# A change to a kernel

A Trainium2 kernel in Tile. Each change is traced through the code before it is run; then its result is given, and at the end why.

## The inputs

From the reference program:

~~~python
D_MODEL = 1024
BATCH = 1
SEQ = 1024
DEPTH = 1
RET_HEADS = 4
RET_DK = 256
RET_DV = 512
RET_CHUNK = 128
RET_QK_W = RET_HEADS * RET_DK
RET_V_W = RET_HEADS * RET_DV
ATT_GROUPS = ((128, 1), (512, 4), (2048, 16))
N_ATT_GROUPS = len(ATT_GROUPS)
ATT_HEADS_PER_GROUP = 4
ATT_HEAD_DIM = 128
ATT_GROUP_W = ATT_HEADS_PER_GROUP * ATT_HEAD_DIM
N_ATT_HEADS = N_ATT_GROUPS * ATT_HEADS_PER_GROUP
REL_BUCKETS = 32
REL_MAX_DIST = 2048
D_FF = 4 * D_MODEL
N_BRANCHES = 2
RMS_EPS = 1e-6
GN_EPS = 1e-5
ROPE_BASE = 10000.0
IN_SIZES = ([RET_QK_W, RET_QK_W, RET_V_W, RET_V_W]
            + [ATT_GROUP_W] * (3 * N_ATT_GROUPS)
            + [D_MODEL] * N_BRANCHES)
IN_COLS = sum(IN_SIZES)
IN_OFFSETS = [sum(IN_SIZES[:i + 1]) for i in range(len(IN_SIZES) - 1)]
kernel_name = "hybrid_retention_dilated_attn_block"
_drawn_inputs = setup_inputs
def setup_inputs(seed: int = 0) -> dict:
    key = jax.random.key(seed)
    ks = jax.random.split(key, 18)
    nrm = jax.random.normal
    f32 = jnp.float32
    return {
        "x": nrm(ks[0], (BATCH, SEQ, D_MODEL), f32),
        "c": nrm(ks[1], (BATCH, D_MODEL), f32),
        "w_ada": nrm(ks[2], (DEPTH, D_MODEL, 6 * D_MODEL), f32) * D_MODEL ** -0.5,
        "b_ada": nrm(ks[3], (DEPTH, 6 * D_MODEL), f32) * 0.02,
        "norm1_g": 1.0 + 0.02 * nrm(ks[4], (DEPTH, D_MODEL), f32),
        "w_in": nrm(ks[5], (DEPTH, D_MODEL, IN_COLS), f32) * D_MODEL ** -0.5,
        "rel_bias": nrm(ks[6], (REL_BUCKETS, N_ATT_HEADS), f32) * 0.5,
        "ret_gn_g": 1.0 + 0.02 * nrm(ks[7], (DEPTH, RET_V_W), f32),
        "ret_gn_b": 0.02 * nrm(ks[8], (DEPTH, RET_V_W), f32),
        "w_ret_out": nrm(ks[9], (DEPTH, RET_V_W, D_MODEL), f32) * RET_V_W ** -0.5,
        "w_att_out": nrm(ks[10], (DEPTH, ATT_GROUP_W, D_MODEL), f32) * ATT_GROUP_W ** -0.5,
        "w_o": nrm(ks[11], (DEPTH, D_MODEL, D_MODEL), f32) * D_MODEL ** -0.5,
        "norm2_g": 1.0 + 0.02 * nrm(ks[12], (DEPTH, D_MODEL), f32),
        "w_ff1": nrm(ks[13], (DEPTH, D_MODEL, D_FF), f32) * D_MODEL ** -0.5,
        "w_ff2": nrm(ks[14], (DEPTH, D_FF, D_MODEL), f32) * D_FF ** -0.5,
        "norm_f_g": 1.0 + 0.02 * nrm(ks[15], (D_MODEL,), f32),
    }
def setup_inputs(seed=0):
    import zlib
    import numpy as np
    out = dict(_drawn_inputs(seed))
    spreads = {}
    factors = {'norm1_g': 5.291,
     'ret_gn_g': 21.418,
     'ret_gn_b': 21.525,
     'norm2_g': 13.749,
     'norm_f_g': 21.063,
     'rel_bias': 14.762}
    for name, (base, spread) in spreads.items():
        noise = np.random.default_rng([zlib.crc32(name.encode()), seed]).standard_normal(out[name].shape)
        drawn = base * np.exp(spread * noise) if base else spread * noise
        out[name] = __import__('jax').numpy.asarray(drawn.astype(out[name].dtype))
    for name, factor in factors.items():
        out[name] = (out[name] * factor).astype(out[name].dtype)
    return out
~~~

## The kernel

This version passes the check below. Parts that the changes do not touch are left out, as marked.

~~~python
import math
from contextlib import ExitStack
import numpy as np
import concourse.bass as bass
import concourse.tile as tile
from concourse import mybir
from concourse._compat import with_exitstack
F32 = mybir.dt.float32
F32R = mybir.dt.float32r
AF = mybir.ActivationFunctionType
ALU = mybir.AluOpType
AX = mybir.AxisListType
P = 128
D = 1024
S = 1024
NK = D // P
H = 4
C = 128
NC = S // C
DV = 512
DFF = 4096
# ... lines 22 to 31 left out
CS_ONE = 140
CS_MH = 141
CS_W = 149
VC_N1 = 0
VC_N2 = 8
VC_NF = 16
VC_BADA = 24
VC_GNG = 72
VC_GNB = 88
VC_W = 104
class Steps:
# ... lines 43 to 48 stand in the diff
        nc = self.nc
        flat = [ld for loads, _, _ in self.steps for ld in loads]
        raws = {}
        state = {"issued": 0, "used": 0, "hold": len(flat)}
        def issue(hold=None):
            state["hold"] = hold or state["hold"]
            while state["issued"] < min(state["hold"], state["used"] + self.depth):
                i = state["issued"]
                raw = self.pool.tile([P, 1024], F32, tag="raw", name=f"raw{i}")
                src = flat[i][0]
                nc.sync.dma_start(raw if len(src.shape) == 2 else raw.rearrange("p (a b) -> p a b", a=src.shape[1]), src)
                raws[i] = raw
                state["issued"] += 1
        results = [[] for _ in self.steps]
        def weights_of(s):
            return sum(getattr(p, "weight", False) for _, p in self.steps[s][0])
        def prepare(s, room, only=False):
            if s >= len(self.steps):
                return
            loads = self.steps[s][0]
            while len(results[s]) < len(loads):
                prep = loads[len(results[s])][1]
                if getattr(prep, "weight", False):
                    if room == 0:
                        return
# ... lines 74 to 83 stand in the diff
            args = [r for r in results[s] if r is not None]
            if manual:
                body(lambda room=3 - mine: prepare(s + 1, room), *args)
            else:
                room = 3 - max(mine, 1)
                for t in (s + 1, s + 2):
                    if t < len(self.steps) and room > 0:
                        done = sum(getattr(p, "weight", False) for _, p in self.steps[t][0][:len(results[t])])
                        prepare(t, room - done, t == s + 2)
                        room -= weights_of(t)
                        if len(results[t]) < len(self.steps[t][0]):
                            break
                body(*args)
@with_exitstack
def block_kernel(ctx, tc, io, stop=None, dbg=None):
    nc = tc.nc
    ctx.enter_context(tc.manual_schedule())
    def fv(t):
        return t.bitcast(F32)
    dram = ctx.enter_context(tc.tile_pool(name="dram", bufs=1, space=bass.MemoryType.DRAM))
    cst = ctx.enter_context(tc.tile_pool(name="cst", bufs=1))
    wraw = ctx.enter_context(tc.tile_pool(name="wraw", bufs=3))
    whl = ctx.enter_context(tc.tile_pool(name="whl", bufs=3))
    psum = ctx.enter_context(tc.tile_pool(name="psum", bufs=2, space=bass.MemoryType.PSUM))
    def ps_mm(name):
        return psum.tile([P, 2, 512], F32, tag="mm", bufs=2, name=name)
    def ps_s(name, shape=(P, 512)):
        return psum.tile(list(shape), F32, tag="s", bufs=4, name=name)
    vec = cst.tile([P, VC_W], F32, name="vec")
    ct = cst.tile([P, CS_W], F32, name="ct")
# ... lines 114 to 119 stand in the diff
    SH1, SC1, G1, SH2, SC2, G2 = (8 * i for i in range(6))
    steps = Steps(nc, wraw, 3)
    def split_w(raw):
        hi = whl.tile([P, 1024], F32R, tag="wh", name=raw.name + "h")
        lo = whl.tile([P, 1024], F32R, tag="wl", name=raw.name + "l")
        nc.scalar.copy(hi, raw)
        nc.vector.tensor_sub(lo, raw, fv(hi))
        return hi, lo
    split_w.weight = True
    def mm3(outs, w, xs, first, last):
        wh, wl = w
        for o, (xh, xl) in zip(outs, xs):
            nc.tensor.matmul(o, wl, xh, start=first, stop=False)
        for o, (xh, xl) in zip(outs, xs):
            nc.tensor.matmul(o, wh, xl, start=False, stop=False)
        for o, (xh, xl) in zip(outs, xs):
            nc.tensor.matmul(o, wh, xh, start=False, stop=last)
    def wk(w, k):
        return w[0][:, k * P:(k + 1) * P], w[1][:, k * P:(k + 1) * P]
    r0 = ExitStack()
    right0 = r0.enter_context(tc.tile_pool(name="right0", bufs=1, side="right"))
    cb = right0.tile([P, 1024], F32, name="cb")
    hpool_ctx = ExitStack()
    hpool = hpool_ctx.enter_context(tc.tile_pool(name="hpool", bufs=1))
    hh = [hpool.tile([P, S], F32R, name=f"hh{k}") for k in range(NK)]
    hl = [hpool.tile([P, S], F32R, name=f"hl{k}") for k in range(NK)]
    def halves(h, l):
        return [(h[:, :512], l[:, :512]), (h[:, 512:], l[:, 512:])]
    hx = [halves(hh[k], hl[k]) for k in range(NK)]
    decay = right0.tile([P, H * C], F32, name="decay")
    cs = right0.tile([P, 2, S], F32, name="cossin")
    st_ctx = ExitStack()
    spool = st_ctx.enter_context(tc.tile_pool(name="spool", bufs=1))
    xt = [spool.tile([P, S], F32, name=f"xt{k}") for k in range(NK)]
    rb1 = spool.tile([P, S], F32, name="rb1")
    bias_d = [[dram.tile([P, 384], F32, name=f"biasd{g}_{a}") for a in range(4)] for g in range(3)]
    early = []
    def early_mod():
        i = len(early)
        if i < 16:
            t = spool.tile([P, 1024], F32, tag="em", bufs=9, name=f"em{i}")
            nc.sync.dma_start(t, io["w_ada"][(SC1, SH1)[i % 2] + i // 2])
            early.append(t)
    def rstd_rows(acc, name, pool):
        nb = acc.shape[1] // P
        ss = ps_s(name + "ss")
        for b in range(nb):
            nc.tensor.matmul(ss[:, b:b + 1], acc[:, b * P:(b + 1) * P], ones, start=True, stop=True)
        rs = pool.tile([P, 8], F32, tag="rs", bufs=2, name=name + "rs")
        nc.vector.tensor_scalar(rs[:, :nb], ss[:, :nb], 1.0 / D, RMS_EPS, op0=ALU.mult, op1=ALU.add)
        nc.gpsimd.tensor_tensor(rs[:, :nb], rs[:, :nb], mhalf[:, :nb], op=ALU.pow)
        return rs
    def rstd_bcast(rs, b0, nb, name):
        rb = ps_s(name + "rb")
        for b in range(nb):
            nc.tensor.matmul(rb[:, b * P:(b + 1) * P], rs[:, b0 + b:b0 + b + 1].to_broadcast([P, P]),
                             ident, start=True, stop=True)
        return rb[:, :nb * P]
    bs1 = spool.tile([P, NK], F32, name="bs1")
    rel = spool.tile([P, 12], F32, name="rel")
    onehot = spool.tile([P, 3 * 384], F32, name="onehot")
    rows = spool.tile([P, 12, 384], F32, name="rows")
    crow = spool.tile([P, S], F32, tag="sq", bufs=2, name="crow")[:1]
# ... lines 183 to 190 stand in the diff
        nc.gpsimd.memset(onehot, 0.0)
        nc.sync.dma_start(crow, io["c"])
        nc.sync.dma_start(rel[:32], io["rel_bias"])
        for k in range(NK):
            nc.sync.dma_start(xt[k], io["xT"][k])
            if k == 2:
                nc.sync.dma_start(onehot[:33], io["onehot"])
        nc.sync.dma_start(ct, io["cst"])
        issue(1)
        early_mod()
        early_mod()
        nc.sync.dma_start(vec, io["vec"])
        issue(2)
        early_mod()
        early_mod()
        issue(3)
        for _ in range(5):
            early_mod()
        pc = ps_mm("pc")
# ... lines 210 to 226 left out
        rs = [rstd_rows(acc1[:, j * 512:(j + 1) * 512], f"n1{j}", spool) for j in range(2)]
# ... lines 228 to 242 left out
        first[i] = ps_s(f"pb{i}")
# ... lines 244 to 263 left out
    def mod_prep(i):
        def prep(raw):
            nc.vector.scalar_tensor_tensor(raw, raw, 1.0, cb, op0=ALU.mult, op1=ALU.mult,
                                           accum_out=mods[:, i:i + 1])
            nc.vector.tensor_add(mods[:, i:i + 1], mods[:, i:i + 1], vec[:, VC_BADA + i:VC_BADA + i + 1])
# ... lines 269 to 271 left out
    def h1_scale(k):
        sh = mods[:, SH1 + k:SH1 + k + 1]
# ... lines 274 to 282 left out
    def proj_mm(ps, w, ks=range(NK)):
        outs = ps if isinstance(ps, list) else [ps[:, 0, :], ps[:, 1, :]]
# ... lines 285 to 291 left out
        for i, _ in enumerate(gen):
# ... lines 293 to 296 left out
        for _ in gen:
# ... lines 298 to 300 left out
        for i, _ in enumerate(main):
# ... lines 302 to 307 left out
    R = {}
    def open_ret():
        st_ctx.close()
        R["p"] = ret_ctx.enter_context(tc.tile_pool(name="ret", bufs=1, reuse_waits="tile"))
        R["state"] = R["p"].tile([P, 2, DV], F32, name="state")
        R["sh"] = R["p"].tile([P, 2, DV], F32R, name="stateh")
# ... lines 314 to 323 left out
    def flat(ps):
        return ps.rearrange("p a b -> p (a b)")
    def rot1(h, i, ps, t=slice(0, S)):
# ... lines 327 to 330 left out
    def rot2(h, i, ps):
        qk = hd["qk"]
        t3, t4 = vtile(f"t3_{h}{i}"), vtile(f"t4_{h}{i}")
# ... lines 334 to 338 left out
        hi, lo = etile(raw.name + "vh", F32R), etile(raw.name + "vl", F32R)
# ... lines 340 to 342 left out
    def jit_qk(h, c):
        p = R["p"]
        src = hd["qk"][:, :, c * C:(c + 1) * C]
# ... lines 346 to 349 left out
    def s_kt(h, c):
        p = R["p"]
        t = hd["j", c]
        ps = ps_s(f"sT{h}{c}")
        for i in range(2):
            nc.tensor.matmul(ps[:, :2 * C], t[:, 0, 2 + i, :], t[:, :, i, :], start=i == 0, stop=False,
                             skip_group_check=True)
            nc.tensor.matmul(ps[:, :C], t[:, 1, 2 + i, :], t[:, 0, i, :], start=False, stop=i == 1,
                             skip_group_check=True)
# ... lines 359 to 378 left out
    def v_mm(ps, wv, c):
        tok = slice(c * C, (c + 1) * C)
        for k in range(NK):
            w = wv[k // 2]
            ws = slice((k % 2) * 512, (k % 2) * 512 + 512)
# ... lines 384 to 403 left out
        hd["on"] = [etile(f"on{h}{e}") for e in range(4)]
    def on_T(h, c):
        po = ps_s(f"oT{h}{c}", (P, 4, P))
        on = hd["o", c]
# ... lines 408 to 411 left out
    def u_final(h):
        for e in range(4):
            i = h * 4 + e
            t = hd["on"][e]
            nc.scalar.activation(t, t, AF.Identity, scale=vec[:, VC_GNG + i:VC_GNG + i + 1],
                                 bias=vec[:, VC_GNB + i:VC_GNB + i + 1])
            (nc.gpsimd if e % 2 == 0 else nc.vector).tensor_mul(t, t, hd["srg"][e])
            nc.sync.dma_start(u_d[i], t)
    def chunk(h, c, ahead, w=None):
# ... lines 421 to 426 left out
        ks = range(4 * (c % 2), 4 * (c % 2) + 4)
        vh, vl = hd["v"][c]
        st, sh, sl = R["state"], R["sh"], R["sl"]
# ... lines 430 to 469 left out
        on = p.tile([P, DV], F32, tag="on", bufs=1, name=f"onm{h}{c}")
# ... lines 471 to 477 left out
    def wsplit(ap):
        return ap, split_w
# ... lines 480 to 523 left out
        hi = whl.tile([P, 1024], F32R, tag="wh", name=raw.name + "h")
        lo = whl.tile([P, 1024], F32R, tag="wl", name=raw.name + "l")
        nc.scalar.copy(hi, raw)
        first["w"] = hi, lo
        first["low"] = lambda: nc.vector.tensor_sub(lo, raw, fv(hi))
# ... lines 529 to 535 left out
        for j, ps in enumerate(first["ps"][2]):
# ... lines 537 to 540 left out
        def body(w):
            ps = ps_mm(f"qkp{h}{which}{i}")
            if which == 0 and i == 0:
                proj_mm(ps, w, range(0, 4))
                on_T(h - 1, NC - 1)
                proj_mm(ps, w, range(4, 8))
                u_final(h - 1)
                new_head(h)
            else:
                proj_mm(ps, w)
            (rot1, rot2)[i](h, which, ps)
# ... lines 552 to 555 left out
        def body(*ws):
            v_proj(h, ws)
# ... lines 558 to 560 left out
        def body(*ws):
            for c in range(NC):
                ps = ps_s(f"av{g}{c}")
                v_mm(ps, ws, c)
                if c % 2 == 0:
                    t = vtile(f"av{g}{c}")
                o = t[:, DV * (c % 2):DV * (c % 2) + DV]
                nc.scalar.copy(o, ps)
                nc.sync.dma_start(va_d[g][c * C:(c + 1) * C], o)
# ... lines 570 to 584 left out
    A = {}
    att_ctx = ExitStack()
    right_ctx = ExitStack()
    def open_att():
        ret_ctx.close()
        r0.close()
        A["r1"] = right_ctx.enter_context(tc.tile_pool(name="right1", bufs=1, side="right", reuse_waits="tile"))
        A["p"] = att_ctx.enter_context(tc.tile_pool(name="att", bufs=1, reuse_waits="tile"))
# ... lines 593 to 626 left out
    def bias_load(pair):
        bt = A["p"].tile([P, 1280], F32, tag="bias", name=f"bias{pair}")
        A["bias"] = bt
        for g in range(3):
            for a in range(2):
                src = bias_d[g][2 * pair + a]
                if g < 2:
                    dst = bt[:, 512 * g + 256 * a:512 * g + 256 * a + 256]
                    off, w = 127, 256
                else:
                    dst = bt[:, 1024 + 128 * a:1024 + 128 * a + 128]
# ... lines 638 to 646 left out
    def att_q(pair, g, a, w, ps, is_q):
        t = "q" if is_q else "k"
        hi, lo = ring(f"{t}h{pair}{g}{a}"), ring(f"{t}l{pair}{g}{a}")
        src, h_, l_ = by_blocks(ps, g), shaped(hi, g), shaped(lo, g)
# ... lines 651 to 656 left out
        A[t, g, a] = (hi, lo)
# ... lines 658 to 662 left out
        for bank in SB[g]:
# ... lines 664 to 715 left out
    def v_prep(pair, g, j):
        def prep(raw):
            if g == 0:
                hi, lo = (A["r1"].tile([P, S], F32R, tag="att", bufs=8, name=f"{n}{pair}{g}{j}") for n in ("vh", "vl"))
            else:
                hi, lo = ring(f"vh{pair}{g}{j}"), ring(f"vl{pair}{g}{j}")
            nc.scalar.copy(hi, raw)
            nc.vector.tensor_sub(lo, raw, fv(hi))
            A["v", g, j] = (hi, lo)
# ... lines 725 to 781 left out
    PT = {
# ... lines 783 to 790 left out
        for i, (q, half, k) in enumerate(bank):
# ... lines 792 to 798 left out
    def pv_mm(g, a, bank, pt, acc, seen):
        ph, pl = pt
        runs = []
        for i, (q, half, k) in enumerate(bank):
# ... lines 803 to 806 left out
        for i, q, k, n in runs:
# ... lines 808 to 811 left out
            first = bk not in seen
# ... lines 813 to 827 left out
            ah = A["r1"].tile([P, S], F32R, tag="att", bufs=8, name=f"ah{h}")
            al = A["r1"].tile([P, S], F32R, tag="att", bufs=8, name=f"al{h}")
# ... lines 830 to 832 left out
    def pv(pair, *groups):
        items = [(g, a, bank) for g in groups for a in range(2) for bank in PT[g]]
# ... lines 835 to 855 left out
    def weave_pv(main, n, pair, *groups):
        parts, waits = sum(4 * len(PT[g]) for g in groups), 2 * len(groups) + 1
# ... lines 858 to 867 left out
    def att_step(pair, i, is_q):
        g, a = combos[i]
        def body(*args):
# ... lines 871 to 883 left out
            elif i > 0 and is_q:
                last = combos[i - 1]
# ... lines 886 to 898 left out
    def cover_step(pair, n):
        i = 4 * pair + n
        def body(w):
            ps = ps_mm(f"gate0{i}")
            gen = proj_gen(ps, w)
            if n == 0:
                weave(gen, 6, scores_gen(pair, *combos[-1]), len(SB[2]), lag=2, rest=False)
                drain(gen)
                scores_end(pair, *combos[-1])
                stats_out(pair, 2)
            elif n == 1:
                drain(at(gen, 5, lambda: weights(pair)))
            elif n == 2:
                for a in range(2):
                    pscale(0, a)
                for j in range(4):
                    gen = at(gen, 3 + j, (lambda j: lambda: pscale(1 + j // 2, j % 2))(j))
                drain(gen)
            else:
                weave_pv(gen, NK - 1, pair, 0)
            if n == 3:
                t = A["r1"].tile([P, S], F32, tag="att", bufs=8, name=f"g0{i}s")
            else:
                t = ring(f"g0{i}s", F32)
            nc.scalar.activation(t, flat(ps), AF.Sigmoid)
            nc.sync.dma_start(gate_d[i], t)
# ... lines 925 to 927 left out
    for pair in range(2):
        for i, (g, a) in enumerate(combos):
            for is_q, src in ((True, io["w_aq"]), (False, io["w_ak"])):
                more = v_loads(0, 1 if is_q else 2) if i == 0 and pair == 1 else []
                steps.add(att_step(pair, i, is_q), [wsplit(src[g * 4 + 2 * pair + a])] + more,
                          manual=i == 0 and pair == 1)
        for n in range(4):
            steps.add(cover_step(pair, n), [wsplit(io["w_gate"][4 * pair + n])] + (v_loads(pair, 0) if n == 3 else []))
    G = {}
    gate_ctx = ExitStack()
    mh_ctx = ExitStack()
    def gate_step(b, i):
        def body(*args):
            w = args[-1]
            ps = ps_mm(f"gate{b}{i}")
            if i == 0:
                weave_pv(at(proj_gen(ps, w), 5, args[0]), NK - 1, 1, 1, 2)
                att_ctx.close()
                G["p"] = gate_ctx.enter_context(
                    tc.tile_pool(name="gates", bufs=1, side="right", reuse_waits="tile"))
            else:
                proj_mm(ps, w)
            t = G["p"].tile([P, S], F32, tag=f"g{b}", bufs=8, name=f"g{b}{i}")
            nc.scalar.activation(t, flat(ps), AF.Sigmoid)
            G[b, i] = t
            for j in {0: (), 7: (6, 7)}.get(i, (i - 1,)):
                G[0, j] = G["p"].tile([P, S], F32, tag="g0", bufs=8, name=f"g0{j}")
                nc.sync.dma_start(G[0, j], gate_d[j])
            if i == 7:
                open_mh()
        return body
    for i in range(8):
        steps.add(gate_step(1, i), [wsplit(io["w_gate"][8 + i])] + (v_loads(1, 1) + v_loads(1, 2) if i == 0 else []),
                  manual=i == 0)
    def open_mh():
        hpool_ctx.close()
        G["mh"] = mh_ctx.enter_context(tc.tile_pool(name="mh", bufs=1, reuse_waits="tile"))
# ... lines 965 to 970 stand in the diff
        def prep(raw):
            if h % 2 == 0:
                r = []
                for j in range(2):
                    s = raw[:, 512 * j:512 * j + 512]
                    hi, lo = mh(f"uh{h}{e}{j}"), mh(f"ul{h}{e}{j}")
                    nc.scalar.copy(hi, s)
                    nc.vector.tensor_sub(lo, s, fv(hi))
                    r.append((hi, lo))
            else:
                hi = A["r1"].tile([P, S], F32R, tag="att", bufs=8, name=f"uh{h}{e}")
                lo = A["r1"].tile([P, S], F32R, tag="att", bufs=8, name=f"ul{h}{e}")
                nc.scalar.copy(hi, raw)
                nc.vector.tensor_sub(lo, raw, fv(hi))
                r = halves(hi, lo)
            G["u", h, e] = r
        return prep
    def k4_mm(ps, w, f, xs):
        for k in range(4):
            mm3([ps[:, 0, :], ps[:, 1, :]], wk(w, 4 * f + k), xs[k], k == 0, k == 3)
    def att_out_step(j):
        def body(w):
            xs = [halves(*A["att", h]) for h in range(4)]
            for f in range(2):
                ps = ps_mm(f"ao{j}{f}")
                k4_mm(ps, w, f, xs)
                m = G[1, 2 * j + f]
                nc.vector.tensor_mul(m, m, flat(ps))
        return body
    def ret_out_step(h, j):
        def body(w):
            xs = [G["u", h, e] for e in range(4)]
            for f in range(2):
                i = 2 * j + f
                ps = ps_mm(f"ro{h}{j}{f}")
                k4_mm(ps, w, f, xs)
                m, sg = G[1, i], G[0, i]
                t = G["mp"].tile([P, S], F32, tag="rl", bufs=2, name=f"rt{h}{i}")
                nc.vector.tensor_mul(t, flat(ps), sg)
                (nc.vector if h == H - 1 else nc.gpsimd).tensor_add(m, m, t)
                if h == H - 1:
                    r = []
                    for hf in range(2):
                        s = m[:, 512 * hf:512 * hf + 512]
                        hi, lo = mh(f"mh{i}{hf}"), mh(f"ml{i}{hf}")
                        nc.scalar.copy(hi, s)
                        nc.vector.tensor_sub(lo, s, fv(hi))
                        r.append((hi, lo))
                    G["m", i] = r
            if h == H - 1 and j > 0:
                x1_load(2 * j - 2)
                x1_load(2 * j - 1)
        return body
    behind = []
    for j in range(4):
        steps.add(att_out_step(j), [wsplit(io["w_att_out"][j])] + behind)
        behind = [(u_d[j], u_prep(0, j))]
    for h in range(H):
# ... lines 1029 to 1037 stand in the diff
        if f == 0:
            acc = pool.tile([P, 512], F32, tag="nacc", bufs=2, name=f"acc{key}")[:, :n]
            nc.scalar.activation(acc, x, AF.Square)
            G["acc", key] = acc
        else:
            sq = pool.tile([P, 512], F32, tag="nsq", bufs=2, name=f"sq{key}{f}")[:, :n]
            nc.scalar.activation(sq, x, AF.Square)
            (nc.vector if f == 7 else nc.gpsimd).tensor_add(G["acc", key], G["acc", key], sq)
    def wo_step(hf, f):
        def body(w):
# ... lines 1048 to 1053 stand in the diff
                mm3([ps], wk(w, k), [G["m", k][hf]], k == 0, k == NK - 1)
            if hf == 1 and f == 2:
                G["rs"] = rstd_rows(G["acc", "n20"], "n20", G["mp"])
            if hf == 1 and f == 3:
# ... lines 1058 to 1131 stand in the diff
            for f in range(2):
                i = 2 * j + f
                ps = ps_mm(f"f2{c}{i}")
                k4_mm(ps, w, f, xs)
                x = G["x1", i]
                nc.vector.scalar_tensor_tensor(x, flat(ps), mods[:, G2 + i:G2 + i + 1], x, op0=ALU.mult, op1=ALU.add)
        return body
    RUNS = ((0, 512), (512, 256), (768, 256))
    WL = {}
    def last_prep(j):
        def prep(raw):
            for f in range(2):
                src = raw[:, 512 * f:512 * f + 512]
                hi, lo = mh(f"wlh{j}{f}"), mh(f"wll{j}{f}")
                nc.scalar.copy(hi, src)
                nc.vector.tensor_sub(lo, src, fv(hi))
                WL[2 * j + f] = (hi, lo)
        return prep
    def ff2_last(r, j):
        t0, n = RUNS[r]
        hs = slice(t0, t0 + n)
        def body():
# ... lines 1154 to 1178 left out
    def fin_rows(r):
        G["rs", r] = rstd_rows(G["acc", f"nf{r}"], f"nf{r}", G["mp"])
    def fin_bcast(r):
        G["rb", r] = rstd_bcast(G["rs", r], 0, RUNS[r][1] // P, f"nf{r}")
    def fin_out(r, tiles):
        t0, n = RUNS[r]
        hs = slice(t0, t0 + n)
        for i in tiles:
            if i % 2 == 0:
                G["fo", r] = staging(r, i)
            o = G["fo", r]
            nc.vector.scalar_tensor_tensor(o[:, i % 2, :], G["x1", i][:, hs], vec[:, VC_NF + i:VC_NF + i + 1],
                                           G["rb", r], op0=ALU.mult, op1=ALU.mult)
            if i % 2 == 1:
                nc.sync.dma_start(io["out"][i - 1:i + 1].rearrange("f p t -> p f t")[:, :, hs], o)
    def staging(r, i):
        n = RUNS[r][1]
        if n == 512:
            t = G["mp"].tile([P, 1024], F32, tag="rl", bufs=2, name=f"out{r}{i}")
        else:
# ... lines 1199 to 1218 stand in the diff
    right_ctx.close()
# ... lines 1220 to 1225 stand in the diff
    return np.ascontiguousarray(t).reshape(k // 512 * 4, P, 1024)
def _vcols(w, width):
    n = w.shape[1] // width
    kk = 1024 // width
    t = w.reshape(NK // kk, kk, P, n, width).transpose(3, 0, 2, 1, 4)
    return np.ascontiguousarray(t).reshape(n * (NK // kk), P, 1024)
def _vec(v):
    return np.asarray(v).reshape(-1, P).T
def _constants():
    f = np.float32
    half = 128
    inv = (f(10000.0) ** (-np.arange(half, dtype=f) / f(half))).astype(f)
    ang = inv[:, None] * np.arange(S, dtype=f)[None, :]
    cossin = np.stack([np.cos(ang), np.sin(ang)], axis=1).astype(f)
    cst = np.zeros((P, CS_W), f)
    decay = np.zeros((P, H * C), f)
    cst[:, CS_ID:CS_ID + P] = np.eye(P, dtype=f)
    i = np.arange(C, dtype=np.float64)
# ... lines 1244 to 1266 left out
def pack(x, c, w_ada, b_ada, norm1_g, w_in, rel_bias, ret_gn_g, ret_gn_b,
         w_ret_out, w_att_out, w_o, norm2_g, w_ff1, w_ff2, norm_f_g):
    A = np.asarray
    w = A(w_in)[0]
    att = w[:, 6144:10752].reshape(1024, 3, 3, 512)
    a = {
        "xT": np.ascontiguousarray(A(x)[0].T).reshape(NK, P, S),
        "c": A(c).reshape(1, D),
        "w_ada": np.ascontiguousarray(A(w_ada)[0].T).reshape(48, P, D),
        "vec": np.ascontiguousarray(np.concatenate(
            [_vec(A(norm1_g)[0]), _vec(A(norm2_g)[0]), _vec(A(norm_f_g)), _vec(A(b_ada)[0]),
             _vec(A(ret_gn_g)[0]), _vec(A(ret_gn_b)[0])], axis=1)),
        "rel_bias": A(rel_bias),
        "w_rq": _cols(w[:, 0:1024]),
        "w_rk": _cols(w[:, 1024:2048]),
        "w_rv": _vcols(w[:, 2048:4096], 512),
        "w_rg": _cols(w[:, 4096:6144]),
        "w_aq": _cols(att[:, :, 0].reshape(1024, 1536)),
        "w_ak": _cols(att[:, :, 1].reshape(1024, 1536)),
        "w_av": _vcols(att[:, :, 2].reshape(1024, 1536), 512),
        "w_gate": _cols(w[:, 10752:12800]),
# ... lines 1288 to 1294 stand in the diff
    return a
def kernel(**inputs):
    import concourse.bacc as _bacc
    from concourse.bass_utils import run_bass_kernel_spmd as _run
    packed = pack(**inputs)
    nc = _bacc.Bacc("TRN2", target_bir_lowering=False, num_devices=1, dynamic_dma_scratch_size=1024)
    arrays, io = {}, {}
    for name, a in packed.items():
        arrays[f"in_{name}_dram"] = a
        io[name] = nc.dram_tensor(f"in_{name}_dram", a.shape, mybir.dt.from_np(a.dtype), kind="ExternalInput").ap()
    io["out"] = nc.dram_tensor("out_0_dram", (NK, P, S), F32, kind="ExternalOutput").ap()
    with tile.TileContext(nc) as tc:
        block_kernel(tc, io)
    r = _run(nc, [arrays], core_ids=[0])
    out = r.results[0]["out_0_dram"].reshape(D, S)
    return np.ascontiguousarray(out.T).reshape(1, S, D)
~~~

## The check

Each version is built for the chip and then run in the instruction-level simulator with its race detector on. The run must end, and the outputs must be finite and agree with the reference within bounds. A version can fail by a data race, a semaphore race, a deadlock, NaN or inf, wrong values, a read of memory that it has not written, or a refusal by the build. The simulator fills memory that was never written with NaN and refuses most reads of bytes that still belong to an earlier tile. Tile gives a tile its slot at its first write; tiles of one tag take their slots in the order in which the code first writes them, while other ready work may be reordered; a deadlock over slots is found when the kernel is built.

## Change 1, to the kernel above

~~~diff
--- before.py
+++ after.py
@@ -43,6 +43,9 @@
     def __init__(self, nc, pool, depth):
         self.nc, self.pool, self.depth = nc, pool, depth
         self.steps = []
+        self.gate = None
+    def mark(self):
+        self.gate = sum(len(loads) for loads, _, _ in self.steps)
     def add(self, body, loads=(), manual=False):
         self.steps.append((list(loads), body, manual))
     def run(self, pre):
@@ -74,10 +77,12 @@
                     room -= 1
                 elif only:
                     return
+                if state["used"] not in raws:
+                    return
                 results[s].append(prep(raws.pop(state["used"])))
                 state["used"] += 1
                 issue()
-        pre(issue, lambda room: prepare(0, room), len(flat))
+        pre(issue, lambda room: prepare(0, room), self.gate, len(flat))
         for s, (loads, body, manual) in enumerate(self.steps):
             prepare(s, len(loads))
             mine = weights_of(s)
@@ -114,6 +119,7 @@
     mods = cst.tile([P, 48], F32, name="mods")
     a1 = cst.tile([P, NK], F32, name="a1")
     a2 = cst.tile([P, NK], F32, name="a2")
+    dsh = cst.tile([P, NK // 2], F32, name="dsh")
     ident = ct[:, CS_ID:CS_ID + P]
     ones = ct[:, CS_ONE:CS_ONE + 1]
     mhalf = ct[:, CS_MH:CS_MH + 8]
@@ -183,8 +189,9 @@
     orow = spool.tile([P, S], F32, tag="sq", bufs=2, name="orow")[:1, :P]
     acc1 = spool.tile([P, S], F32, name="acc1")
     first = {}
-    def startup(issue, prepare, n_loads):
-        first["release"] = lambda: issue(n_loads)
+    def startup(issue, prepare, n_gate, n_loads):
+        first["release"] = lambda: issue(n_gate)
+        first["release all"] = lambda: issue(n_loads)
         nc.vector.memset(rel, 0.0)
         nc.vector.memset(rel[32:33], 1.0)
         nc.vector.memset(orow, 1.0)
@@ -965,6 +972,8 @@
         nc.vector.scalar_tensor_tensor(a2, mods[:, SC2:SC2 + NK], 1.0, vec[:, VC_N2:VC_N2 + NK],
                                        op0=ALU.add, op1=ALU.mult)
         G["mp"] = mh_ctx.enter_context(tc.tile_pool(name="mp", bufs=1, reuse_waits="tile"))
+        sh = mods[:, SH2:SH2 + NK].rearrange("p (m j) -> p m j", j=2)
+        nc.vector.tensor_sub(dsh, sh[:, :, 0], sh[:, :, 1])
     def mh(name):
         return G["mh"].tile([P, 512], F32R, tag="mh", bufs=32, name=name)
     def u_prep(h, e):
@@ -1029,9 +1038,9 @@
         for j in range(4):
             steps.add(ret_out_step(h, j), [wsplit(io["w_ret_out"][4 * h + j])] + behind)
             behind = [(u_d[4 * (h + 1) + j], u_prep(h + 1, j))] if h + 1 < H else []
-    def x1_load(f):
-        t = G["p"].tile([P, S], F32, tag="g0", bufs=8, name=f"x1_{f}")
-        nc.sync.dma_start(t, io["xT"][f])
+    def x1_load(f, src=None):
+        t = G["p"].tile([P, S], F32, tag="g0", bufs=8, name=f"x1{'r' if src else ''}_{f}")
+        nc.sync.dma_start(t, (src or io["xT"])[f])
         G["x1", f] = t
     def norm_acc(x, f, key, pool):
         n = x.shape[1]
@@ -1048,6 +1057,15 @@
             if hf == 0 and f == 0:
                 x1_load(6)
                 x1_load(7)
+            if (hf, f) == (1, 4):
+                for q, part in ((0, 1), (1, 1), (0, 2), (1, 2)):
+                    w1_load(q, part)
+            if (hf, f) == (1, 5):
+                w1_load(2, 1)
+            if (hf, f) == (1, 6):
+                wprep((0, "11"), (0, "12"))
+            if (hf, f) == (1, 7):
+                wprep((1, "11"), (1, "12"), (0, "s1"), (1, "s1"))
             hs = slice(512 * hf, 512 * hf + 512)
             ps = ps_s(f"wo{hf}{f}")
             for k in range(NK):
@@ -1058,74 +1076,225 @@
                 G["rb"] = rstd_bcast(G["rs"], 0, 4, "n20")
             x = G["x1", f][:, hs]
             nc.vector.scalar_tensor_tensor(x, ps, mods[:, G1 + f:G1 + f + 1], x, op0=ALU.mult, op1=ALU.add)
+            nc.sync.dma_start(x1_d[f][:, hs], x)
             norm_acc(x, f, f"n2{hf}", G["mp"])
             if hf == 1 and f >= 3:
-                h2_tiles(0, ((0, 1), (2, 3), (4, 5), (6,), (7,))[f - 3])
+                h2_first(((0, 1), (2, 3), (4, 5), (6,), (7,))[f - 3])
         return body
-    def h2_tiles(hf, ks):
-        hs = slice(512 * hf, 512 * hf + 512)
+    x1_d = [dram.tile([P, S], F32, name=f"x1d{f}") for f in range(8)]
+    X = {}
+    def h2_first(ks):
         def low():
-            k, t, hi, lo = G.pop("h2low")
+            k, t, lo, hi = G.pop("h2low")
             nc.vector.scalar_tensor_tensor(lo, t, mods[:, SH2 + k:SH2 + k + 1], fv(hi), op0=ALU.add, op1=ALU.subtract)
         for k in ks:
-            t = G["mp"].tile([P, 512], F32, tag="h2t", bufs=2, name=f"h2t{hf}{k}")
-            nc.vector.scalar_tensor_tensor(t, G["x1", k][:, hs], a2[:, k:k + 1], G["rb"], op0=ALU.mult, op1=ALU.mult)
-            hi, lo = mh(f"h2h{hf}{k}"), mh(f"h2l{hf}{k}")
+            t = G["x1", k][:, :512]
+            nc.vector.scalar_tensor_tensor(t, t, a2[:, k:k + 1], G["rb"], op0=ALU.mult, op1=ALU.mult)
+            hi, lo = mh(f"h2h{k}"), mh(f"h2l{k}")
             nc.scalar.activation(hi, t, AF.Identity, bias=mods[:, SH2 + k:SH2 + k + 1])
-            G["h2", hf, k] = (hi, lo)
+            X[("11", "21")[k % 2], k // 2] = (hi, lo)
             if "h2low" in G:
                 low()
-            G["h2low"] = (k, t, hi, lo)
+            G["h2low"] = (k, t, lo, hi)
         if ks[-1] == NK - 1:
             low()
     for hf in range(2):
         for f in range(8):
             steps.add(wo_step(hf, f), [wsplit(io["w_o"][f])])
-    M = {}
-    def relu2(ps, dst, name):
-        n = dst[0].shape[1]
-        r = G["mp"].tile([P, 1024], F32, tag="rl", bufs=2, name=name)
-        v = r[:, :n]
-        nc.scalar.activation(v, ps, AF.Relu)
-        nc.gpsimd.tensor_mul(v, v, v)
-        nc.scalar.copy(dst[0], v)
-        nc.vector.tensor_sub(dst[1], v, fv(dst[0]))
-    def a_tile(t):
-        pool, tag = ((A["r1"], "att"), (G["p"], "g1"))[t % 2]
-        hi = pool.tile([P, S], F32R, tag=tag, bufs=8, name=f"a{t}h")
-        lo = pool.tile([P, S], F32R, tag=tag, bufs=8, name=f"a{t}l")
-        M["a", t] = (hi, lo)
-        return hi, lo
-    def ff1_half(t, hf, w):
-        ps = ps_s(f"f1{t}{hf}")
+    steps.mark()
+    M, W1 = {}, {}
+    NQ = DFF // 256
+    ORDER = ("11", "s1", "s3", "s2", "12", "22", "s4")
+    OPERAND = {"11": "11", "12": "21", "s1": "t1", "s2": "t2", "s3": "t3", "22": "t4", "s4": "22"}
+    BANK = {"11": 0, "12": 0, "s1": 1, "s4": 1, "s2": 2, "s3": 3, "22": 3}
+    a_d = [dram.tile([P, S], F32, name=f"ad{t}") for t in range(2 * NQ)]
+    wslots = ["att"] * 4 + ["wh", "wl"] * 3
+    def w1_load(q, part):
+        if q < 2 and part == 2:
+            t = G["p"].tile([P, 1024], F32, tag="g1", bufs=8, name=f"w1r{q}{part}")
+        elif q < 3:
+            t = wraw.tile([P, 1024], F32, tag="raw", name=f"w1r{q}{part}")
+        else:
+            t = G["p"].tile([P, 1024], F32, tag="g0", bufs=8, name=f"w1r{q}{part}")
+        nc.sync.dma_start(t, io["w_ff1"][2 * q + part - 1])
+        W1[q, part] = t
+    def wprep(*items):
+        for q, n in items:
+            b11, b12 = W1[q, 1][:, :512], W1[q, 1][:, 512:]
+            b21, b22 = W1[q, 2][:, :512], W1[q, 2][:, 512:]
+            if n in ("s1", "s2", "s3", "s4"):
+                if n == "s1":
+                    W1[q, "sum"] = G["mp"].tile([P, 2, 512], F32, tag="rl", bufs=2, name=f"ws{q}")
+                src = W1[q, "sum"][:, int(n == "s3")]
+                x, y = {"s1": (b21, b22), "s2": (src, b11), "s3": (b21, b11), "s4": (src, b12)}[n]
+                nc.vector.tensor_add(src, x, y)
+            else:
+                src = {"11": b11, "12": b12, "22": b22}[n]
+            tag = wslots.pop(0)
+            if tag == "att":
+                t = A["r1"].tile([P, 1024], F32R, tag="att", bufs=8, name=f"wc{q}{n}")
+            else:
+                t = whl.tile([P, 1024], F32R, tag=tag, name=f"wc{q}{n}")
+            nc.scalar.copy(t[:, :512], src)
+            nc.vector.tensor_sub(t[:, 512:], src, fv(t[:, :512]))
+            W1[q, n] = t, tag
+    def product(q, n, ms=range(4)):
+        if ("ps", q) not in M:
+            M["ps", q] = [*(ps_mm(f"f1{q}")[:, i] for i in range(2)), ps_s(f"f1{q}b"), ps_s(f"f1{q}c")]
+        t, tag = W1[q, n]
+        o = M["ps", q][BANK[n]]
+        for m in ms:
+            mm3([o], (t[:, m * P:m * P + P], t[:, 512 + m * P:512 + m * P + P]), [X[OPERAND[n], m]],
+                m == 0 and n not in ("12", "s4", "22"), m == 3 and n not in ("11", "s1", "s3"))
+        if ms[-1] == 3:
+            wslots.append(tag)
+    def relu2(q, n, src):
+        if ("out", q) not in M:
+            M["out", q] = [G["p"].tile([P, S], F32, tag="g0", bufs=8, name=f"a{2 * q + i}") for i in range(2)]
+        i, t = int(n[0]) - 1, int(n[1]) - 1
+        o = M["out", q][i][:, 512 * t:512 * t + 512]
+        if len(src) == 1:
+            nc.scalar.activation(o, src[0], AF.Relu)
+        else:
+            (nc.vector.tensor_add if n == "12" else nc.vector.tensor_sub)(o, *src)
+            nc.scalar.activation(o, o, AF.Relu)
+        nc.scalar.activation(o, o, AF.Square)
+        if n in ("12", "21"):
+            nc.sync.dma_start(a_d[2 * q + i], M["out", q][i])
+    def post(q, n):
+        a, d, b, c = M["ps", q]
+        if n == "11":
+            M["u", q] = G["mp"].tile([P, 512], F32, tag="nsq", bufs=2, name=f"u{q}")
+            nc.scalar.copy(M["u", q], a)
+        elif n == "s2":
+            M["v", q] = G["mp"].tile([P, 512], F32, tag="h2t", bufs=2, name=f"v{q}")
+            nc.vector.tensor_sub(M["u", q], M["u", q], b)
+            nc.vector.tensor_sub(M["v", q], c, M["u", q])
+            relu2(q, "22", (M["v", q], d))
+        elif n == "12":
+            relu2(q, "11", (a,))
+        elif n == "22":
+            relu2(q, "21", (c, M["u", q]))
+        elif n == "s4":
+            relu2(q, "12", (M["u", q], d))
+    def x_split(name, m, src, pool, tag, bufs, k=None):
+        if tag == "mh":
+            hi, lo = mh(f"x{name}{m}h"), mh(f"x{name}{m}l")
+        else:
+            t = pool.tile([P, 1024], F32R, tag=tag, bufs=bufs, name=f"x{name}{m}")
+            hi, lo = t[:, :512], t[:, 512:]
+        X[name, m] = hi, lo
+        if k is None:
+            nc.scalar.copy(hi, src)
+            return lambda: nc.vector.tensor_sub(lo, src, fv(hi))
+        sh = mods[:, SH2 + k:SH2 + k + 1]
+        nc.scalar.activation(hi, src, AF.Identity, bias=sh)
+        return lambda: nc.vector.scalar_tensor_tensor(lo, src, sh, fv(hi), op0=ALU.add, op1=ALU.subtract)
+    def ff1(ahead):
+        def t_(k, half):
+            return G["x1", k][:, 512 * half:512 * half + 512]
+        def norm(k):
+            t = t_(k, 1)
+            nc.vector.scalar_tensor_tensor(t, t, a2[:, k:k + 1], G["rb"], op0=ALU.mult, op1=ALU.mult)
+        product(0, "11")
+        G["rs"] = rstd_rows(G["acc", "n21"], "n21", G["mp"])
+        wprep((0, "s3"), (1, "s3"))
+        product(1, "11")
+        product(0, "12", range(0, 1))
+        G["rb"] = rstd_bcast(G["rs"], 0, 4, "n21")
+        product(0, "12", range(1, 4))
+        product(1, "12")
+        post(0, "11")
+        wprep((0, "22"), (1, "22"))
+        post(1, "11")
+        low = None
+        for m in range(4):
+            norm(2 * m)
+            t1 = t_(2 * m, 0)
+            nc.vector.tensor_sub(t1, t1, t_(2 * m, 1))
+            if low:
+                low()
+            low = x_split("t1", m, t1, None, "mh", 32)
+        norm(1)
+        low()
+        product(0, "s1")
+        product(1, "s1")
+        lows = []
+        for m in range(4):
+            if m > 0:
+                norm(2 * m + 1)
+            lows.append(x_split("22", m, t_(2 * m + 1, 1), None, "mh", 32, 2 * m + 1))
+            t3 = t_(2 * m, 1)
+            nc.vector.scalar_tensor_tensor(t3, t3, dsh[:, m:m + 1], t_(2 * m + 1, 1), op0=ALU.add, op1=ALU.subtract)
+            if m > 0:
+                low()
+            low = x_split("t3", m, t3, G["p"], "g1", 8)
+        wprep((0, "s2"))
+        low()
+        product(0, "s3")
+        product(1, "s3")
+        for l in lows:
+            l()
+        wprep((1, "s2"))
+        for m in range(4):
+            k = 2 * m + 1
+            t2 = t_(k, 1)
+            nc.vector.scalar_tensor_tensor(t2, t2, mods[:, SH2 + k:SH2 + k + 1], t_(2 * m, 0), op0=ALU.add, op1=ALU.add)
+            if m > 0:
+                low()
+            low = x_split("t2", m, t2, G["p"], "g1", 8)
+        wprep((0, "s4"))
+        low()
+        product(0, "s2")
+        product(1, "s2")
+        w1_load(2, 2)
+        wprep((1, "s4"))
+        for m in range(4):
+            k = 2 * m + 1
+            t4 = t_(k, 0)
+            nc.vector.scalar_tensor_tensor(t4, t4, mods[:, SH2 + k:SH2 + k + 1], t_(k, 1), op0=ALU.add, op1=ALU.subtract)
+            if m > 0:
+                low()
+            low = x_split("t4", m, t4, A["r1"], "att", 8)
+        low()
         for k in range(NK):
-            mm3([ps], wk(w, k), [G["h2", hf, k]], k == 0, k == NK - 1)
-        hs = slice(512 * hf, 512 * hf + 512)
-        hi, lo = M["a", t]
-        relu2(ps, (hi[:, hs], lo[:, hs]), f"rl{t}{hf}")
-    def ff1_first(ahead, *ws):
-        for t in range(3):
-            a_tile(t)
-            ps = ps_s(f"f1{t}0")
-            for k in range(NK):
-                mm3([ps], wk(ws[t], k), [G["h2", 0, k]], k == 0, k == NK - 1)
-                if t == 0 and k == 4:
-                    G["rs"] = rstd_rows(G["acc", "n21"], "n21", G["mp"])
-                if t == 1 and k == 1:
-                    G["rb"] = rstd_bcast(G["rs"], 0, 4, "n21")
-                    h2_tiles(1, range(8))
-            relu2(ps, [x[:, :512] for x in M["a", t]], f"rl{t}0")
-        for t in range(3):
-            ff1_half(t, 1, ws[t])
-            if t == 0:
-                ahead(1)
-    def ff1(t):
-        def body(w):
-            ps = ps_mm(f"f1{t}")
-            for k in range(NK):
-                mm3([ps[:, 0, :], ps[:, 1, :]], wk(w, k), [G["h2", 0, k], G["h2", 1, k]], k == 0, k == NK - 1)
-            relu2(flat(ps), a_tile(t), f"rl{t}")
-        return body
+            del G["x1", k]
+        for q in (3, 4):
+            for part in (1, 2):
+                w1_load(q, part)
+        for q in range(2):
+            post(q, "s2")
+        for q in range(2):
+            post(q, "12")
+        sums = [(q, n) for q in range(2, NQ) for n in ORDER]
+        items = [(q, n) for n in ("s4", "22") for q in range(2)] + sums
+        for i, (q, n) in enumerate(items):
+            if q > 2 and n == ORDER[0] and q + 2 < NQ:
+                for part in (1, 2):
+                    w1_load(q + 2, part)
+            if q == NQ - 1:
+                if n == "11":
+                    first["release all"]()
+                if n in ("s2", "12"):
+                    for f in range(3):
+                        x1_load(f + 3 * (n == "12"), x1_d)
+            product(q, n)
+            while sums and len(wslots) > 1:
+                wprep(sums.pop(0))
+            post(q, n)
+            if q == NQ - 1 and n == "12":
+                ahead()
+        x1_load(6, x1_d)
+        x1_load(7, x1_d)
+    def a_prep(t):
+        def prep(raw):
+            pool, tag = ((G["p"], "g1"), (A["r1"], "att"))[t // 4 % 2]
+            hi = pool.tile([P, S], F32R, tag=tag, bufs=8, name=f"a{t}h")
+            lo = pool.tile([P, S], F32R, tag=tag, bufs=8, name=f"a{t}l")
+            nc.scalar.copy(hi, raw)
+            nc.vector.tensor_sub(lo, raw, fv(hi))
+            M["a", t] = (hi, lo)
+        return prep
     def ff2(c, j):
         def body(w):
             xs = [halves(*M["a", 4 * c + k]) for k in range(4)]
@@ -1199,20 +1368,16 @@
             t = G["mh"].tile([P, 512], F32, tag="mh", bufs=32, name=f"out{r}{i}")
         return t.rearrange("p (f t) -> p f t", f=2)
     nff = DFF // P
-    steps.add(ff1_first, [wsplit(io["w_ff1"][t]) for t in range(3)], manual=True)
-    steps.add(ff1(3), [wsplit(io["w_ff1"][3])])
+    steps.add(ff1, manual=True)
+    behind = [(a_d[t], a_prep(t)) for t in range(4)]
     for c in range(7):
-        seq = [(1, 4), (2, 0), (2, 1), (2, 2), (2, 3), (1, 5), (1, 6), (1, 7)]
-        if c == 6:
-            seq = [(1, 4), (2, 0), (2, 1), (1, 5), (1, 6), (1, 7), (2, 2), (2, 3)]
-        for kind, i in seq:
-            if kind == 1:
-                steps.add(ff1(4 * c + i), [wsplit(io["w_ff1"][4 * c + i])])
-            else:
-                steps.add(ff2(c, i), [wsplit(io["w_ff2"][4 * c + i])])
+        for j in range(4):
+            steps.add(ff2(c, j), behind + [wsplit(io["w_ff2"][4 * c + j])])
+            behind = [(a_d[4 * c + 4 + j], a_prep(4 * c + 4 + j))]
     for r in range(3):
         for j in range(4):
-            steps.add(ff2_last(r, j), [(io["w_ff2"][28 + j], last_prep(j))] if r == 0 else [])
+            steps.add(ff2_last(r, j), behind + [(io["w_ff2"][28 + j], last_prep(j))] if r == 0 else [])
+            behind = []
     steps.run(startup)
     mh_ctx.close()
     gate_ctx.close()
@@ -1220,6 +1385,10 @@
 def _cols(w):
     k, n = w.shape
     return np.ascontiguousarray(w.reshape(k // P, P, n // P, P).transpose(2, 1, 0, 3)).reshape(n // P, P, -1)
+def _pairs(w):
+    k, n = w.shape
+    t = w.reshape(k // 256, 2, P, n // 256, 2, P).transpose(3, 4, 2, 1, 0, 5)
+    return np.ascontiguousarray(t).reshape(n // P, P, -1)
 def _k4(w):
     k = w.shape[0]
     t = w.reshape(k // 512, 4, P, 4, 2, P).transpose(0, 3, 2, 4, 1, 5)
@@ -1288,7 +1457,7 @@
         "w_ret_out": _k4(A(w_ret_out)[0]),
         "w_att_out": _k4(A(w_att_out)[0]),
         "w_o": _cols(A(w_o)[0]),
-        "w_ff1": _cols(A(w_ff1)[0]),
+        "w_ff1": _pairs(A(w_ff1)[0]),
         "w_ff2": _k4(A(w_ff2)[0]),
     }
     a.update(_constants())
~~~

### Trace

1. Hunks in order.
 - `Steps`: `gate`, `mark()`, an early return in `prepare` when the next raw is not loaded, and an extra `pre` argument.
 - `dsh` [P, 4] in `cst`, written in `open_mh` from `mods`.
 - `startup`: releases loads to the gate, and later all of them.
 - `x1_load(f, src)`, tag `g0`.
 - `wo_step`: early `w1_load`/`wprep`, a store to `x1_d`, and `h2_first` in place of `h2_tiles`.
 - FF1 is replaced by a seven-product Strassen-Winograd scheme: `product`, `post`, `relu2`, `wprep`, `x_split`, `ff1`. It uses tags `att`, `wh`, `wl`, `raw`, `g0`, `g1`, `mh`, `rl`, `nsq`, `h2t`, PSUM tags `mm` and `s`, and DRAM `a_d`.
 - Step list: FF2 reloads `a_d` through `a_prep`.
 - Host: `_pairs` replaces `_cols` for `w_ff1`.

2. Loads and gate. `mark()` follows the sixteen `wo` steps, so `issue(n_gate)` ends with their loads. At `wo(1,4)` two later weights are already prepared, so the last `wo` raw is issued before the first `w1_load`, and tag `raw` keeps its order. `first["release all"]()` comes at q = 15, "11". At `wo(1,7)`, `prepare` for step s+2 meets a load that is not a weight and returns through `only`. The early return leaves nothing behind, because `prepare(s, len(loads))` runs again before each body. Closed.

3. Host layout. `_pairs` transposes to (q, i, P, j, m, col), so tile 2q+i holds 1024 columns, the first 512 for even k tiles (j = 0) and the rest for odd. `wprep` names b11, b12 = part 1 and b21, b22 = part 2. `X["11"]` is even k, tokens 0–511, and `X["21"]` odd k; `("11", "21")[k % 2], k // 2` agrees.

4. Operands. With B the shifted h2 blocks, t1 = B11−B12 (the shift cancels). t3 adds `dsh` = sh_even − sh_odd, giving B12−B22. t2 = B22+t1. t4 = B21−t2. Weights: s1 = b21+b22, s2 = s1+b11, s3 = b21+b11, s4 = s2+b12. `int(n == "s3")` keeps s3 in half 1 and the running sum in half 0, so s2 and s4 update s1 in order.

5. Does the algebra close? Let p1 = b11·B11, p2 = b12·B21, p6 = s2·t2, q1 = s1·t1, q3 = s3·t3, q4 = b22·t4, p3 = s4·B22. Expanding the products gives:
 - C11 = p1+p2.
 - C22 = q3−(p1−p6)−q1.
 - C21 = q3+q4−(p1−p6).
 - C12 = (p1−p6)+q1+p3.

 `post("s2")` makes u = u−b and v = c−u, then v−d. `post("22")` makes c−u, and `post("s4")` makes u+d. All are right provided u held p1 alone when `post("11")` copied it.

6. When is u copied? `BANK = {"11": 0, "12": 0, ...}`: products 11 and 12 share bank a. `product` starts a group only for `n not in ("12", "s4", "22")`, so 12 adds onto 11. The Trainium skill's PSUM page says a matmul without `first_mm` accumulates where the bit is set, and 11 set those bits.
 - Middle trip, q = 7: `ORDER` runs "11", then `post(7, "11")` copies a, three products later "12". u = p1. Right.
 - Last, q = 15: the same order.
 - First trips, q = 0 and 1, are in the `ff1` prologue: `product(0, "11")`, `product(1, "11")`, `product(0, "12", range(0, 1))`, `product(0, "12", range(1, 4))`, `product(1, "12")`, and only then `post(0, "11")` and, after `wprep((0, "22"), (1, "22"))`, `post(1, "11")`.

 In the prologue, therefore, `nc.scalar.copy(M["u", q], a)` stands after all four m of product 12. Tile orders the read after the earlier writes of that bank, so u = p1+p2 on every schedule.

7. Does a later line undo that? The uses of `M["u", q]` are `tensor_sub(u, u, b)`, `v = c - u`, `c - u` and `u + d`; none subtracts p2. `post(q, "12")` reads only a. Hence for q = 0 and 1 the values before relu are C22−p2, C21−p2 and C12+p2; C11 stays right. Each p2 is b12·B21, half the contraction, comparable to the output itself. Tiles a0 to a3 are wrong in three of four quarters, go to `a_d` and into FF2 for every output feature. The values stay finite.

8. PSUM slots. Each q takes one `mm` tile (two banks) and two `s` tiles. First writes of `s`: ss, rb, c0, c1, b0, b1. With four slots, b0 and b1 take those of ss (released by `rstd_rows`) and rb (last read by `norm(7)`, before s3). `mm` for q = 2 follows `post(0, "s4")`. No cycle.

9. `wslots` by hand. Ten tags. The first pops give `att` to 11 and 12 of q = 0, 1; `wh`, `wl` to s1; `wh`, `wl` to s3; `wh`, `wl` to 22; `att` to both s2 and both s4. That is eight `att` tiles, and t4's four reuse the slots of 11 and 12, whose products are finished. Each `wslots.append(tag)` follows its product, so no tag exceeds its buffers.

10. Other tags. `mh`: 16 h2 halves, 8 for t1, 8 for 22, 32 in all. `g1`: two weight tiles, four t3, four t2; the last two t2 wait for the part-2 weights, whose final reads (`22`, s3) come earlier. `g0`: four weight tiles and four output tiles after `del G["x1", k]`. The fourth `raw` weight, `w1_load(2, 2)`, follows the last read of (0, part 1) by `(0, "s4")`. `a_d` halves are both written before each store: 11 before 12, 22 before 21.

11. Legality and reads. `tensor_sub(v, c, u)` takes one PSUM input; so do `(v, d)`, `(c, u)` and `(u, d)`. GpSimd sees no PSUM here. Copying bank a mid-group in the main loop is a synchronised read of a partial sum, which the Trainium skill's PSUM page allows. `x1_d` halves are stored before `h2_first` overwrites `x1` in place, and the reload at q = 15 finds both halves written.

12. Weighing. Slots, loads, operand signs and operand placement close at the lines named. The one fault is step 6: the copies of p1 for q = 0 and 1 come after product 12 has been added to the same bank. It holds on every schedule, is ordered (no race) and is finite. The forecast is a complete run whose output differs from the reference.

Verdict before the run: it gives wrong values (chance of passing: 4 in 100).

### Result

The version deadlocked.

~~~text
DeadlockException: Deadlock detected!
Tile f10_12124 (needed by I-12235, InstMatmult from kernel.py::138) is waiting for a slot of tag 'mm' of pool 'psum' (bufs=2); all of that tag's slots are held by f10_12123, f11_12155.
If the tiles on a line above must be live at the same time, raise bufs= for their tag or give some of them another tag.
  line 1475, in kernel: with tile.TileContext(nc) as tc:
~~~

## Trying a fix

The message says the second tile named `f10`, 12124, waits for an `mm` slot (bufs=2) while `f10_12123` and `f11_12155` hold both. In `product`, the generator in `M["ps", q]` calls `ps_mm(f"f1{q}")` once for each `i`, so each q gets two tiles and uses one bank of each. Bank a of q = 0 and of q = 1 fills both slots; `product(0, "s1")` then first writes bank d, before `post(0, "12")` and `post(1, "12")`, which stand after it, read the a banks. Step 8 counted one tile for each q. The repair must call `ps_mm` once and slice both banks, as planned; more buffers would need PSUM. Step 6's separate fault also holds: each copy of p1 must precede product 12 of the same q.

~~~diff
--- before.py
+++ after.py
@@ -1141,5 +1141,6 @@
     def product(q, n, ms=range(4)):
         if ("ps", q) not in M:
-            M["ps", q] = [*(ps_mm(f"f1{q}")[:, i] for i in range(2)), ps_s(f"f1{q}b"), ps_s(f"f1{q}c")]
+            pair = ps_mm(f"f1{q}")
+            M["ps", q] = [pair[:, 0], pair[:, 1], ps_s(f"f1{q}b"), ps_s(f"f1{q}c")]
         t, tag = W1[q, n]
         o = M["ps", q][BANK[n]]
@@ -1201,11 +1202,11 @@
         wprep((0, "s3"), (1, "s3"))
         product(1, "11")
+        post(0, "11")
+        post(1, "11")
         product(0, "12", range(0, 1))
         G["rb"] = rstd_bcast(G["rs"], 0, 4, "n21")
         product(0, "12", range(1, 4))
         product(1, "12")
-        post(0, "11")
         wprep((0, "22"), (1, "22"))
-        post(1, "11")
         low = None
         for m in range(4):
~~~

Two `mm` tiles now carry four banks for q = 0 and 1, and q = 2 waits only for reads already placed before its first product. The early copies hold p1 alone, so the expansion of step 5 applies to every q. The two `nsq` slots are free by then, and no count grows. The risk left is another slot or range fault that the build had not reached; the hand counts of `g0`, `raw`, `wh` and `wl` close. Chance of passing: 80 in 100.

The patched version stopped with an error in the simulator.

~~~text
RuntimeError: Attempt to read from psum tensor f10_12123 but that data is in the middle of an accumulation group. 
~~~

### A second try, on top of the first

The `mm` deadlock is gone, and a fault it hid now shows: `f10_12123` is read while its accumulation group is open. The first such read is likely `nc.scalar.copy(M["u", q], a)`, since `product` withholds stop at m == 3 for "11", "s1" and "s3". The same slip sits at `post(q, "s2")`, which reads q1 in d and q3 in c before "s4" and "22" close those groups. The flags came with this change. Each product must therefore be a closed group of its own, and the first partial of each bank must be kept in SBUF: p1 in a new tile of tag `nacc`, q3 in v = q3−(p1−p6), and q1 added to u after v−d. Stopping alone would leave the second product without a start outside any group.

~~~diff
--- before.py
+++ after.py
@@ -1147,5 +1147,5 @@
         for m in ms:
             mm3([o], (t[:, m * P:m * P + P], t[:, 512 + m * P:512 + m * P + P]), [X[OPERAND[n], m]],
-                m == 0 and n not in ("12", "s4", "22"), m == 3 and n not in ("11", "s1", "s3"))
+                m == 0, m == 3)
         if ms[-1] == 3:
             wslots.append(tag)
@@ -1158,5 +1158,5 @@
             nc.scalar.activation(o, src[0], AF.Relu)
         else:
-            (nc.vector.tensor_add if n == "12" else nc.vector.tensor_sub)(o, *src)
+            (nc.vector.tensor_sub if n == "22" else nc.vector.tensor_add)(o, *src)
             nc.scalar.activation(o, o, AF.Relu)
         nc.scalar.activation(o, o, AF.Square)
@@ -1168,4 +1168,6 @@
             M["u", q] = G["mp"].tile([P, 512], F32, tag="nsq", bufs=2, name=f"u{q}")
             nc.scalar.copy(M["u", q], a)
+            M["p1", q] = G["mp"].tile([P, 512], F32, tag="nacc", bufs=2, name=f"p1{q}")
+            nc.scalar.copy(M["p1", q], a)
         elif n == "s2":
             M["v", q] = G["mp"].tile([P, 512], F32, tag="h2t", bufs=2, name=f"v{q}")
@@ -1173,8 +1175,9 @@
             nc.vector.tensor_sub(M["v", q], c, M["u", q])
             relu2(q, "22", (M["v", q], d))
+            nc.vector.tensor_add(M["u", q], M["u", q], d)
         elif n == "12":
-            relu2(q, "11", (a,))
+            relu2(q, "11", (M["p1", q], a))
         elif n == "22":
-            relu2(q, "21", (c, M["u", q]))
+            relu2(q, "21", (M["v", q], c))
         elif n == "s4":
             relu2(q, "12", (M["u", q], d))
~~~

No bank is read inside a group, and every second product starts only after the reads of the first. The sums stay C11 = p1+p2, C22 = v−q1, C21 = v+q4, C12 = (p1−p6+q1)+p3, each with one PSUM input. `nacc` holds two p1 tiles after `rstd_rows` has read acc n21; u and v keep two tiles each. Left are the slots of the late loads at q = 15 and a numerical bound. Chance of passing: 80 in 100.

The patched version passed the check.

The run confirms that `product` now builds, has no read inside an open group and passes; the patched version was not run on a chip. No hunk was tested alone, so the moved `post` calls rest on step 6's algebra. The first patch cures the deadlock and, by reading, the late copies of p1. The second meets the check's rule on open groups, and removes no fault that a chip would meet. It gives up adding pairs of products in PSUM, for a `nacc` tile, a copy and extra VectorE adds. "Each product must therefore be a closed group of its own" is too strong: the hardware permits a synchronised partial read.

## Why change 1 failed

Tile gives a slot at the first write, and a tile is whatever one call of the allocator returns, not what its slices cover. Tag `mm` has `bufs=2`, and a wait for a slot cannot depend on a read that itself needs the waiting write or work queued behind it. Before the change each body of `ff1(t)` made one `ps_mm` tile and used both of its halves, and `ff1_first` took only `ps_s` tiles for its products.

The second rule is the check's: for these matmuls it refuses a read of PSUM data whose accumulation group is still open. Before the change FF1 read a bank only after the stop at `k == NK - 1`. The Trainium skill's PSUM page allows a synchronised read of a partial sum on hardware, so this refusal alone is not evidence of wrong values there.

The third is step 6's: p1 has to be copied before product 12 is added to its bank. Moving those copies does not free an `mm` slot.

On a chip. The build stops while the instructions are being ordered, so no program exists and nothing reaches a chip.

The trace in hindsight. Step 8 went wrong: "Each q takes one `mm` tile (two banks)" and "No cycle". It assumed that the two halves came from one tile, though the printed generator calls `ps_mm` for each `i`. Step 12 repeats the slip by closing slots, and its "The one fault is step 6" is false for the same reason.

Step 11 asked whether a partial sum may be read on the hardware, and its answer holds there. It did not ask whether the check would accept a read before a stop, and step 5's reads of q1 and q3 needed the same question.

Step 6 still appears right by reading: u would have held p1+p2 in the prologue. The patched version copies p1 before any product 12, but no run shows the wrong values, since the failing version never finished its build. Step 12 ranked that fault first, although a deadlock found at build time is met before any value.

To carry over. When PSUM tiles are made inside a comprehension or generator, count the calls of the allocator rather than the slices taken, then compare the tiles live before the first release with the tag's `bufs`. Under this check, for matmuls issued as in `mm3`, find for every read of a bank the stop flag that closes its group; the hardware itself asks only that a read of a partial sum be synchronised.
